# A change to a kernel

A Trainium2 kernel in Tile for eight cores. Each change is traced through the code before it is run; then its result is given, and at the end why.

## The reference

~~~python
import jax, jax.numpy as jnp
from jax import lax
import numpy as np
D_MODEL = 1024
BATCH = 1
SEQ = 1024
DEPTH = 1
SB_HEADS = 8
SB_HEAD_DIM = 64
SB_WIDTH = SB_HEADS * SB_HEAD_DIM
Q_BLOCK = 128
CONV_GROUPS = 8
CONV_GROUP_DIM = 64
CONV_WIDTH = CONV_GROUPS * CONV_GROUP_DIM
CONV_KSIZE = 3
N_BRANCHES = 2
N_GROUPS = 4
EXPERTS_PER_GROUP = 8
N_EXPERTS = N_GROUPS * EXPERTS_PER_GROUP
TOP_K_IN_GROUP = 2
D_EXPERT = 256
NORM_EPS = 1e-6
IN_SIZES = (SB_WIDTH, SB_WIDTH, SB_WIDTH, CONV_WIDTH, CONV_WIDTH, CONV_WIDTH, D_MODEL, D_MODEL)
IN_PROJ_WIDTH = sum(IN_SIZES)
IN_SPLITS = tuple(int(s) for s in np.cumsum(IN_SIZES)[:-1])
kernel_name = "hybrid_stickbreak_shortconv_hmoe"
def rms_norm(x, g):
    xf = x.astype(jnp.float32)
    y = xf * lax.rsqrt(jnp.mean(xf * xf, axis=-1, keepdims=True) + NORM_EPS)
    return (y * g.astype(jnp.float32)).astype(x.dtype)
def stick_breaking_attention(q, k, v):
    B, H, S, dh = q.shape
    n_blocks = S // Q_BLOCK
    scale = SB_HEAD_DIM ** -0.5
    kf = k.astype(jnp.float32)
    vf = v.astype(jnp.float32)
    key_pos = jnp.arange(S)
    def one_block(i):
        start = i * Q_BLOCK
        qb = lax.dynamic_slice_in_dim(q, start, Q_BLOCK, axis=2).astype(jnp.float32)
        z = jnp.einsum('bhqd,bhkd->bhqk', qb, kf) * scale
        q_pos = start + jnp.arange(Q_BLOCK)
        mask = key_pos[None, :] < q_pos[:, None]
        neg_log_1m_beta = jnp.where(mask, jax.nn.softplus(z), 0.0)
        tail = lax.cumsum(neg_log_1m_beta, axis=3, reverse=True) - neg_log_1m_beta
        a = jnp.where(mask, jnp.exp(jax.nn.log_sigmoid(z) - tail), 0.0)
        return jnp.einsum('bhqk,bhkd->bhqd', a, vf)
    out = lax.map(one_block, jnp.arange(n_blocks))
    out = jnp.transpose(out, (1, 0, 3, 2, 4)).reshape(B, S, H * dh)
    return out.astype(q.dtype)
def short_conv_mixer(b_gate, c_gate, u, conv_w):
    S = u.shape[1]
    cu = c_gate * u
    cu_pad = jnp.pad(cu, ((0, 0), (CONV_KSIZE - 1, 0), (0, 0)))
    y = conv_w[0] * cu_pad[:, 0:S]
    for j in range(1, CONV_KSIZE):
        y = y + conv_w[j] * cu_pad[:, j:j + S]
    return b_gate * y
def hierarchical_moe(h, w_rg, b_rg, w_re, b_re, w_gate, w_up, w_down):
    N = h.shape[0]
    hf = h.astype(jnp.float32)
    g_logits = hf @ w_rg.astype(jnp.float32) + b_rg.astype(jnp.float32)
    g_prob = jax.nn.softmax(g_logits, axis=-1)
    _, g_idx = lax.top_k(g_logits, 1)
    g_w = jnp.take_along_axis(g_prob, g_idx, axis=-1)
    e_logits = (hf @ w_re.astype(jnp.float32) + b_re.astype(jnp.float32)).reshape(N, N_GROUPS, EXPERTS_PER_GROUP)
    e_in_group = jnp.take_along_axis(e_logits, g_idx[:, :, None], axis=1)[:, 0]
    top_v, top_i = lax.top_k(e_in_group, TOP_K_IN_GROUP)
    top_w = jax.nn.softmax(top_v, axis=-1)
    within = jnp.sum(jax.nn.one_hot(top_i, EXPERTS_PER_GROUP, dtype=jnp.float32) * top_w[..., None], axis=1)
    combine = (jax.nn.one_hot(g_idx[:, 0], N_GROUPS, dtype=jnp.float32)[:, :, None]
               * within[:, None, :] * g_w[:, :, None]).astype(h.dtype)
    y = jnp.zeros_like(h)
    for g in range(N_GROUPS):
        sl = slice(g * EXPERTS_PER_GROUP, (g + 1) * EXPERTS_PER_GROUP)
        act = jax.nn.silu(jnp.einsum('nd,edf->nef', h, w_gate[sl])) * jnp.einsum('nd,edf->nef', h, w_up[sl])
        act = act * combine[:, g, :, None]
        y = y + jnp.einsum('nef,efd->nd', act, w_down[sl])
    return y
def setup_float32(seed: int = 0) -> dict:
    key = jax.random.key(0)
    ks = jax.random.split(key, 20)
    f32 = jnp.float32
    nrm = lambda k, shape, fan_in: jax.random.normal(k, shape, f32) * (fan_in ** -0.5)
    gain = lambda k, shape: 1.0 + 0.05 * jax.random.normal(k, shape, f32)
    return {
        "x": jax.random.normal(ks[0], (BATCH, SEQ, D_MODEL), f32),
        "norm_mix_g": gain(ks[1], (DEPTH, D_MODEL)),
        "w_in": nrm(ks[2], (DEPTH, D_MODEL, IN_PROJ_WIDTH), D_MODEL),
        "q_norm_g": gain(ks[3], (DEPTH, SB_HEAD_DIM)),
        "k_norm_g": gain(ks[4], (DEPTH, SB_HEAD_DIM)),
        "conv_w": nrm(ks[5], (DEPTH, CONV_KSIZE, CONV_WIDTH), CONV_KSIZE),
        "w_sb_branch": nrm(ks[6], (DEPTH, SB_WIDTH, D_MODEL), SB_WIDTH),
        "w_conv_branch": nrm(ks[7], (DEPTH, CONV_WIDTH, D_MODEL), CONV_WIDTH),
        "w_out": nrm(ks[8], (DEPTH, D_MODEL, D_MODEL), D_MODEL),
        "norm_ffn_g": gain(ks[9], (DEPTH, D_MODEL)),
        "w_router_group": nrm(ks[10], (DEPTH, D_MODEL, N_GROUPS), D_MODEL),
        "b_router_group": 0.01 * jax.random.normal(ks[11], (DEPTH, N_GROUPS), f32),
        "w_router_expert": nrm(ks[12], (DEPTH, D_MODEL, N_EXPERTS), D_MODEL),
        "b_router_expert": 0.01 * jax.random.normal(ks[13], (DEPTH, N_EXPERTS), f32),
        "w_gate_e": nrm(ks[14], (DEPTH, N_EXPERTS, D_MODEL, D_EXPERT), D_MODEL),
        "w_up_e": nrm(ks[15], (DEPTH, N_EXPERTS, D_MODEL, D_EXPERT), D_MODEL),
        "w_down_e": nrm(ks[16], (DEPTH, N_EXPERTS, D_EXPERT, D_MODEL), D_EXPERT),
    }
def reference_float32(x, norm_mix_g, w_in, q_norm_g, k_norm_g, conv_w, w_sb_branch, w_conv_branch,
              w_out, norm_ffn_g, w_router_group, b_router_group, w_router_expert,
              b_router_expert, w_gate_e, w_up_e, w_down_e):
    B, S, D = x.shape
    for l in range(DEPTH):
        h = rms_norm(x, norm_mix_g[l])
        proj = h @ w_in[l]
        q, k, v, c_b, c_c, c_u, g_a, g_b = jnp.split(proj, IN_SPLITS, axis=-1)
        q = rms_norm(q.reshape(B, S, SB_HEADS, SB_HEAD_DIM), q_norm_g[l]).transpose(0, 2, 1, 3)
        k = rms_norm(k.reshape(B, S, SB_HEADS, SB_HEAD_DIM), k_norm_g[l]).transpose(0, 2, 1, 3)
        v = v.reshape(B, S, SB_HEADS, SB_HEAD_DIM).transpose(0, 2, 1, 3)
        branch_a = stick_breaking_attention(q, k, v) @ w_sb_branch[l]
        branch_b = short_conv_mixer(c_b, c_c, c_u, conv_w[l]) @ w_conv_branch[l]
        merged = jax.nn.sigmoid(g_a) * branch_a + jax.nn.sigmoid(g_b) * branch_b
        x = x + merged @ w_out[l]
        h2 = rms_norm(x, norm_ffn_g[l]).reshape(B * S, D)
        y = hierarchical_moe(h2, w_router_group[l], b_router_group[l], w_router_expert[l],
                             b_router_expert[l], w_gate_e[l], w_up_e[l], w_down_e[l])
        x = x + y.reshape(B, S, D)
    return x
_drawn_inputs = setup_float32
def setup_float32(seed=0):
    import zlib
    import numpy as np
    out = dict(_drawn_inputs(seed))
    spreads = {}
    factors = {'q_norm_g': 2.741, 'k_norm_g': 3.267, 'b_router_group': 4.12, 'b_router_expert': 3.675}
    for name, (base, spread) in spreads.items():
        noise = np.random.default_rng([zlib.crc32(name.encode()), seed]).standard_normal(out[name].shape)
        drawn = base * np.exp(spread * noise) if base else spread * noise
        out[name] = __import__('jax').numpy.asarray(drawn.astype(out[name].dtype))
    for name, factor in factors.items():
        out[name] = (out[name] * factor).astype(out[name].dtype)
    return out
def setup_inputs():
    return {k: jnp.asarray(v).astype(jnp.bfloat16) for k, v in setup_float32(0).items()}
def reference(**inputs):
    out = reference_float32(**{k: v.astype(jnp.float32) for k, v in inputs.items()})
    return jax.tree.map(lambda v: v.astype(jnp.bfloat16), out)
~~~

## The kernel

This version passes the check below.

~~~python
import numpy as np
import ml_dtypes
from concourse import mybir
import concourse.bass as bass
BF = mybir.dt.bfloat16
F32 = mybir.dt.float32
U32 = mybir.dt.uint32
ACT = mybir.ActivationFunctionType
ALU = mybir.AluOpType
AX = mybir.AxisListType
GROUPS = [list(range(8))]
C = 24
HC = C // 2
NE = 4
EC = NE * C
EPS = 1e-6
BIG = 1e30
def input_shard_spec():
    cores = ("core_a", "core_b", "hbm")
    return {
        "w_gate_e": (None, cores, None, None),
        "w_up_e": (None, cores, None, None),
        "w_down_e": (None, cores, None, None),
    }
def _consts():
    i = np.arange(128)
    ident = np.eye(128)
    maskneg = np.where(i[None, :] < i[:, None], 0.0, -BIG)
    s1 = (i[None, :] == i[:, None] + 1) * 1.0
    s2 = (i[None, :] == i[:, None] + 2) * 1.0
    c1 = (i[None, :] + 128 == i[:, None] + 1) * 1.0
    c2 = (i[None, :] + 128 == i[:, None] + 2) * 1.0
    upper = (i[:, None] < i[None, :]) * 1.0
    iota32 = np.broadcast_to(np.arange(32)[None, :], (128, 32))
    iotac = np.broadcast_to(np.arange(1, C + 1)[None, :], (128, C))
    t = np.concatenate([ident, maskneg, s1, s2, c1, c2, upper, iota32, iotac], axis=1)
    return np.ascontiguousarray(t.astype(ml_dtypes.bfloat16))
def kernel(tc, ins, outs):
    nc = tc.nc
    out = outs[0]
    x_d = ins["x"][0]
    w_in = ins["w_in"][0]
    pid = nc.sync.partition_id()
    with tc.sbuf_pool(name="per", bufs=1) as per, tc.sbuf_pool(name="wk", bufs=2) as wk:
        pha_cm = tc.sbuf_pool(name="pha", bufs=1)
        pha = pha_cm.__enter__()
        wka_cm = tc.sbuf_pool(name="wka", bufs=2)
        wka = wka_cm.__enter__()
        cst_np = _consts()
        cst_d = nc.inline_tensor(cst_np, name="cst_tab")
        cst = per.tile([128, cst_np.shape[1]], BF, name="cst")
        nc.scalar.dma_start(out=cst[:], in_=cst_d[:, :])
        ident = cst[:, 0:128]
        maskneg = cst[:, 128:256]
        sh = [ident, cst[:, 256:384], cst[:, 384:512]]
        ca = [None, cst[:, 512:640], cst[:, 640:768]]
        upper = cst[:, 768:896]
        iota32 = cst[:, 896:928]
        iotac = cst[:, 928:928 + C]
        idf = per.tile([128, 128], F32, name="idf")
        nc.gpsimd.tensor_copy(idf[:], ident)
        nhalf = per.tile([128, 16], F32, name="nhalf")
        nc.gpsimd.memset(nhalf[:], -0.5)
        x_sb = pha.tile([128, 8, 1024], BF, name="x_sb")
        w1 = pha.tile([128, 8, 6, 64], BF, name="w1")
        w2 = pha.tile([128, 8, 2, 128], BF, name="w2")
        gm = per.tile([128, 8], BF, name="gm")
        for t in range(2):
            nc.sync.dma_start(out=x_sb[:, t, :], in_=x_d[t * 128:(t + 1) * 128, :])
        nc.scalar.dma_start(out=gm[:], in_=ins["norm_mix_g"][0].rearrange("(k p) -> p k", p=128))
        w1v = w_in[:, 0:3072].rearrange("(k p) (j c) -> p k j c", p=128, c=512)
        for k in range(8):
            nc.sync.dma_start(out=w1[:, k, :, :], in_=w1v[:, k, :, bass.ds(pid * 64, 64)])
        for t in range(2, 8):
            nc.sync.dma_start(out=x_sb[:, t, :], in_=x_d[t * 128:(t + 1) * 128, :])
        gq = per.tile([64, 2], BF, name="gq")
        nc.scalar.dma_start(out=gq[:, 0:1], in_=ins["q_norm_g"].rearrange("o d -> d o"))
        nc.scalar.dma_start(out=gq[:, 1:2], in_=ins["k_norm_g"].rearrange("o d -> d o"))
        cw = pha.tile([128, 3, 64], BF, name="cw")
        nc.sync.dma_start(
            out=cw[:],
            in_=ins["conv_w"][0][:, bass.ds(pid * 64, 64)].unsqueeze(0).to_broadcast([128, 3, 64]),
        )
        w2v = w_in[:, 3072:5120].rearrange("(k p) (j c) -> p k j c", p=128, c=1024)
        for j in range(2):
            nc.sync.dma_start(out=w2[:, :, j, :], in_=w2v[:, :, j, bass.ds(pid * 128, 128)])
        xo = per.tile([128, 1024], BF, name="xo")
        nc.sync.dma_start(out=xo[:], in_=x_d[bass.ds(pid * 128, 128), :])
        wbr = per.tile([128, 8, 1024], BF, name="wbr")
        nc.sync.dma_start(out=wbr[0:64, :, :], in_=ins["w_sb_branch"][0].rearrange("(h p) n -> p h n", p=64))
        nc.sync.dma_start(out=wbr[64:128, :, :], in_=ins["w_conv_branch"][0].rearrange("(h p) n -> p h n", p=64))
        wo = per.tile([128, 8, 1024], BF, name="wo")
        nc.sync.dma_start(out=wo[:], in_=ins["w_out"][0].rearrange("(k p) n -> p k n", p=128))
        wr = per.tile([128, 8, 36], BF, name="wr")
        nc.sync.dma_start(out=wr[:, :, 0:4], in_=ins["w_router_group"][0].rearrange("(k p) n -> p k n", p=128))
        nc.sync.dma_start(out=wr[:, :, 4:36], in_=ins["w_router_expert"][0].rearrange("(k p) n -> p k n", p=128))
        g2 = per.tile([128, 8], BF, name="g2")
        nc.sync.dma_start(out=g2[:], in_=ins["norm_ffn_g"][0].rearrange("(k p) -> p k", p=128))
        br = per.tile([128, 36], BF, name="br")
        nc.sync.dma_start(out=br[:, 0:4], in_=ins["b_router_group"][:, :].to_broadcast([128, 4]))
        nc.sync.dma_start(out=br[:, 4:36], in_=ins["b_router_expert"][:, :].to_broadcast([128, 32]))
        wg = per.tile([128, NE, 8, 256], BF, name="wg")
        wu = per.tile([128, NE, 8, 256], BF, name="wu")
        wd = per.tile([128, NE, 2, 1024], BF, name="wd")
        for e in range(NE):
            nc.sync.dma_start(out=wg[:, e], in_=ins["w_gate_e"][0, e].rearrange("(k p) f -> p k f", p=128))
            nc.sync.dma_start(out=wu[:, e], in_=ins["w_up_e"][0, e].rearrange("(k p) f -> p k f", p=128))
            nc.sync.dma_start(out=wd[:, e], in_=ins["w_down_e"][0, e].rearrange("(k p) n -> p k n", p=128))
        gmf = per.tile([128, 8], F32, name="gmf")
        nc.vector.tensor_copy(gmf[:], gm[:])
        gqf = per.tile([64, 2], F32, name="gqf")
        nc.vector.tensor_copy(gqf[:], gq[:])
        gqk = per.tile([64, 1], F32, name="gqk")
        nc.vector.tensor_scalar(gqk[:], gqf[:, 0:1], gqf[:, 1:2], 0.125, ALU.mult, ALU.mult)
        for k in range(8):
            nc.vector.tensor_scalar(w1[:, k], w1[:, k], gmf[:, k:k + 1], None, ALU.mult)
        ssx = per.tile([128, 8], F32, name="ssx")
        rx = per.tile([128, 8], F32, name="rx")
        xT = pha.tile([128, 8, 8, 128], BF, name="xT")
        pj = pha.tile([128, 8, 6, 64], BF, name="pj")
        qn = pha.tile([128, 8, 2, 64], BF, name="qn")
        qT = pha.tile([64, 1024], BF, name="qT")
        kT = pha.tile([64, 1024], BF, name="kT")
        sg = per.tile([128, 8, 256], BF, name="sg")
        so = per.tile([128, 8, 128], BF, name="so")
        gt = per.tile([128, 8, 256], BF, name="gt")
        ro = per.tile([128, 8, 128], BF, name="ro")
        x1 = per.tile([128, 1024], F32, name="x1")
        with tc.psum_pool(name="psz", bufs=2) as psz, tc.psum_pool(name="psm", bufs=2) as psm, \
                tc.psum_pool(name="pst", bufs=2) as pst:
            for t in range(8):
                junk = wka.tile([128, 1024], BF, name="junk")
                nc.scalar.activation(junk[:], x_sb[:, t, :], ACT.Square, accum_out=ssx[:, t:t + 1])
                nc.vector.tensor_scalar(rx[:, t:t + 1], ssx[:, t:t + 1], 1.0 / 1024, EPS, ALU.mult, ALU.add)
                nc.gpsimd.tensor_tensor(rx[:, t:t + 1], rx[:, t:t + 1], nhalf[:, 0:1], ALU.pow)
                pt = pst.tile([128, 8, 128], BF, name="pt")
                for k in range(8):
                    nc.tensor.transpose(pt[:, k, :], x_sb[:, t, k * 128:(k + 1) * 128], ident)
                nc.vector.tensor_copy(xT[:, t], pt[:])
                pp = psm.tile([128, 512], F32, name="pp")
                for k in range(8):
                    nc.tensor.matmul(pp[:, 0:384], xT[:, t, k, :], w1[:, k].rearrange("p j c -> p (j c)"),
                                     start=(k == 0), stop=(k == 7))
                nc.scalar.mul(pj[:, t].rearrange("p j c -> p (j c)"), pp[:, 0:384], rx[:, t:t + 1])
                sq = wka.tile([128, 2, 64], F32, name="sq")
                nc.gpsimd.tensor_tensor(sq[:], pj[:, t, 0:2, :], pj[:, t, 0:2, :], ALU.mult)
                sn = wka.tile([128, 2], F32, name="sn")
                nc.vector.tensor_reduce(sn[:], sq[:], AX.X, ALU.add)
                nc.vector.tensor_scalar(sn[:], sn[:], 1.0 / 64, EPS, ALU.mult, ALU.add)
                nc.gpsimd.tensor_tensor(sn[:], sn[:], nhalf[:, 0:2], ALU.pow)
                for j in range(2):
                    nc.vector.tensor_scalar(qn[:, t, j, :], pj[:, t, j, :], sn[:, j:j + 1], None, ALU.mult)
                pq = pst.tile([128, 8, 128], BF, name="pt")
                for j in range(2):
                    nc.tensor.transpose(pq[0:64, j, :], qn[:, t, j, :], ident)
                nc.scalar.mul(qT[:, t * 128:(t + 1) * 128], pq[0:64, 0, :], gqk[:, 0:1])
                nc.vector.tensor_copy(kT[:, t * 128:(t + 1) * 128], pq[0:64, 1, :])
                L = (t + 1) * 128
                zp = psz.tile([128, 1024], F32, name="zp")
                for n0 in range(0, L, 512):
                    n1 = min(L, n0 + 512)
                    last = n1 == L
                    nc.tensor.matmul(zp[:, n0:n1], qT[:, t * 128:L], kT[:, n0:n1], start=True, stop=not last)
                    if last:
                        nc.tensor.matmul(zp[:, L - 128:L], ident, maskneg, start=False, stop=True)
                omb = wka.tile([128, 1025], F32, name="omb")
                nc.gpsimd.memset(omb[:, L:L + 1], 1.0)
                nc.scalar.activation(omb[:, 0:L], zp[:, 0:L], ACT.Sigmoid, scale=-1.0)
                beta = wka.tile([128, 1024], BF, name="beta")
                nc.scalar.activation(beta[:, 0:L], zp[:, 0:L], ACT.Sigmoid)
                cex = wka.tile([128, 1024], BF, name="cex")
                nc.vector.tensor_tensor_scan(cex[:, 0:L][:, ::-1], omb[:, 1:L + 1][:, ::-1],
                                             omb[:, 1:L + 1][:, ::-1], 1.0, ALU.mult, ALU.bypass)
                am = wka.tile([128, 1024], BF, name="am")
                nc.vector.tensor_tensor(am[:, 0:L], beta[:, 0:L], cex[:, 0:L], ALU.mult)
                pa = pst.tile([128, 8, 128], BF, name="pt")
                for j in range(t + 1):
                    nc.tensor.transpose(pa[:, j, :], am[:, j * 128:(j + 1) * 128], ident)
                aT = wka.tile([128, 8, 128], BF, name="aT")
                nc.vector.tensor_copy(aT[:, 0:t + 1], pa[:, 0:t + 1])
                po = psm.tile([128, 512], F32, name="pp")
                for j in range(t + 1):
                    nc.tensor.matmul(po[0:64, 0:128], pj[:, j, 2, :], aT[:, j, :], start=(j == 0), stop=(j == t))
                nc.scalar.copy(so[0:64, t, :], po[0:64, 0:128])
            for j in range(2):
                for k in range(8):
                    nc.vector.tensor_scalar(w2[:, k, j, :], w2[:, k, j, :], gmf[:, k:k + 1], None, ALU.mult)
            for t in range(8):
                pp = psm.tile([128, 512], F32, name="pp")
                for k in range(8):
                    nc.tensor.matmul(pp[:, 0:256], xT[:, t, k, :], w2[:, k].rearrange("p j c -> p (j c)"),
                                     start=(k == 0), stop=(k == 7))
                nc.scalar.activation(sg[:, t, :], pp[:, 0:256], ACT.Sigmoid, scale=rx[:, t:t + 1])
            cu = pha.tile([128, 8, 64], BF, name="cu")
            nc.gpsimd.tensor_tensor(cu[:], pj[:, :, 4, :], pj[:, :, 5, :], ALU.mult)
            cws = pha.tile([128, 3, 8, 64], BF, name="cws")
            for j in range(3):
                nc.gpsimd.tensor_tensor(cws[:, j], cu[:], cw[:, j:j + 1, :].to_broadcast([128, 8, 64]), ALU.mult)
            py = psm.tile([128, 512], F32, name="pp")
            pyv = py[:].rearrange("p (t c) -> p t c", t=8)
            for s in range(3):
                nc.tensor.matmul(pyv, sh[s], cws[:, 2 - s], start=(s == 0), stop=False)
            for s in (1, 2):
                nc.tensor.matmul(pyv[:, 1:8, :], ca[s], cws[:, 2 - s, 0:7, :], start=False, stop=(s == 2))
            yb = pha.tile([128, 8, 64], BF, name="yb")
            nc.vector.tensor_tensor(yb[:], pyv, pj[:, :, 3, :], ALU.mult)
            pyt = pst.tile([128, 8, 128], BF, name="pt")
            for t in range(8):
                nc.tensor.transpose(pyt[64:128, t, :], yb[:, t, :], ident)
            nc.vector.tensor_copy(so[64:128], pyt[64:128])
        with tc.collective(replica_groups=GROUPS, shared_outs=[gt[:], ro[:]], sems=2) as cc:
            s0, s1 = cc.sems
            i0 = cc.remote_dma_broadcast_einops(gt[:], sg[:], remote_sem=s0, rearrange="R p S f -> S p R f")
            i1 = cc.remote_dma_broadcast_einops(ro[:], so[:], remote_sem=s1, rearrange="R p S f -> S p R f")
            cc.wait_inc(s0, i0, acquire=[gt[:]])
            cc.wait_inc(s1, i1, acquire=[ro[:]])
        wka_cm.__exit__(None, None, None)
        pha_cm.__exit__(None, None, None)
        phb_cm = tc.sbuf_pool(name="phb", bufs=1, reuse_waits="tile")
        phb = phb_cm.__enter__()
        g2f = per.tile([128, 8], F32, name="g2f")
        nc.vector.tensor_copy(g2f[:], g2[:])
        wrf = per.tile([128, 8, 36], F32, name="wrf")
        nc.gpsimd.tensor_tensor(wrf[:], wr[:], g2f[:].unsqueeze(2).to_broadcast([128, 8, 36]), ALU.mult)
        ss2 = per.tile([128, 2], F32, name="ss2")
        x1s = phb.tile([128, 1024], BF, name="x1s")
        x1T = phb.tile([128, 8, 128], F32, name="x1T")
        lg = per.tile([128, 40], F32, name="lg")
        with tc.psum_pool(name="psa", bufs=1) as psa, tc.psum_pool(name="psb", bufs=2) as psb:
            mg = phb.tile([128, 1024], BF, name="mg")
            pA = psa.tile([128, 1024], F32, name="pA")
            pB = psa.tile([128, 1024], F32, name="pB")
            for n in range(2):
                ns = slice(n * 512, (n + 1) * 512)
                for h in range(8):
                    nc.tensor.matmul(pA[:, ns], ro[0:64, h, :], wbr[0:64, h, ns], start=(h == 0), stop=(h == 7))
                    nc.tensor.matmul(pB[:, ns], ro[64:128, h, :], wbr[64:128, h, ns], start=(h == 0), stop=(h == 7))
                ma = wk.tile([128, 512], BF, name="ma")
                mb = wk.tile([128, 512], BF, name="mb")
                gv = gt[:, 4 * n:4 * n + 4, :].rearrange("p r (j c) -> p r j c", j=2)
                nc.vector.tensor_tensor(ma[:].rearrange("p (r c) -> p r c", r=4),
                                        pA[:, ns].rearrange("p (r c) -> p r c", r=4), gv[:, :, 0, :], ALU.mult)
                nc.vector.tensor_tensor(mb[:].rearrange("p (r c) -> p r c", r=4),
                                        pB[:, ns].rearrange("p (r c) -> p r c", r=4), gv[:, :, 1, :], ALU.mult)
                nc.vector.tensor_tensor(mg[:, ns], ma[:], mb[:], ALU.add)
            pm = psb.tile([128, 8, 128], BF, name="pm")
            mT = phb.tile([128, 8, 128], BF, name="mT")
            for k in range(8):
                nc.tensor.transpose(pm[:, k, :], mg[:, k * 128:(k + 1) * 128], ident)
            nc.scalar.copy(mT[:, 0:4], pm[:, 0:4])
            nc.vector.tensor_copy(mT[:, 4:8], pm[:, 4:8])
            for n in range(2):
                ns = slice(n * 512, (n + 1) * 512)
                px = psb.tile([128, 512], F32, name="px")
                for k in range(8):
                    nc.tensor.matmul(px[:], mT[:, k, :], wo[:, k, ns], start=(k == 0), stop=(k == 7))
                nc.vector.tensor_tensor(x1[:, ns], px[:], xo[:, ns], ALU.add)
                junk2 = wk.tile([128, 512], BF, name="junk2")
                nc.scalar.activation(junk2[:], x1[:, ns], ACT.Square, accum_out=ss2[:, n:n + 1])
            r2 = per.tile([128, 1], F32, name="r2")
            nc.vector.tensor_tensor(r2[:], ss2[:, 0:1], ss2[:, 1:2], ALU.add)
            nc.vector.tensor_scalar(r2[:], r2[:], 1.0 / 1024, EPS, ALU.mult, ALU.add)
            nc.gpsimd.tensor_tensor(r2[:], r2[:], nhalf[:, 0:1], ALU.pow)
            for n in range(2):
                p1 = psa.tile([128, 1024], F32, name="pA" if n == 0 else "pB")
                for k in range(4):
                    nc.tensor.transpose(p1[:, k * 128:(k + 1) * 128], x1[:, (4 * n + k) * 128:(4 * n + k + 1) * 128], idf[:])
                if n == 0:
                    nc.scalar.copy(x1T[:, 0:4], p1[:, 0:512].rearrange("p (k c) -> p k c", k=4))
                else:
                    nc.vector.tensor_copy(x1T[:, 4:8], p1[:, 0:512].rearrange("p (k c) -> p k c", k=4))
            pl = psb.tile([128, 512], F32, name="px")
            for k in range(8):
                nc.tensor.matmul(pl[:, 0:36], x1T[:, k, :], wrf[:, k, :], start=(k == 0), stop=(k == 7))
            nc.scalar.mul(x1s[:], x1[:], r2[:, 0:1])
            nc.vector.memset(lg[:, 4:8], -BIG)
            nc.vector.scalar_tensor_tensor(lg[:, 0:4], pl[:, 0:4], r2[:, 0:1], br[:, 0:4], ALU.mult, ALU.add)
            nc.vector.scalar_tensor_tensor(lg[:, 8:40], pl[:, 4:36], r2[:, 0:1], br[:, 4:36], ALU.mult, ALU.add)
        gmx = per.tile([128, 8], F32, name="gmx")
        gix = per.tile([128, 8], U32, name="gix")
        nc.vector.max(gmx[:], lg[:, 0:8])
        nc.vector.max_index(gix[:], gmx[:], lg[:, 0:8])
        gif = per.tile([128, 1], F32, name="gif")
        nc.vector.tensor_copy(gif[:], gix[:, 0:1])
        pen = per.tile([128, 4], F32, name="pen")
        nc.vector.tensor_scalar(pen[:], iota32[:, 0:4], gif[:, 0:1], -BIG, ALU.not_equal, ALU.mult)
        em = per.tile([128, 4, 8], F32, name="em")
        nc.vector.tensor_tensor(em[:], lg[:, 8:40].rearrange("p (g e) -> p g e", g=4),
                                pen[:].unsqueeze(2).to_broadcast([128, 4, 8]), ALU.add)
        emv = em[:].rearrange("p g e -> p (g e)")
        emx = per.tile([128, 8], F32, name="emx")
        eix = per.tile([128, 8], U32, name="eix")
        nc.vector.max(emx[:], emv)
        nc.vector.max_index(eix[:], emx[:], emv)
        eif = per.tile([128, 2], F32, name="eif")
        nc.vector.tensor_copy(eif[:], eix[:, 0:2])
        M1 = per.tile([128, 32], BF, name="M1")
        M2 = per.tile([128, 32], BF, name="M2")
        MM = per.tile([128, 32], BF, name="MM")
        nc.vector.tensor_scalar(M1[:], iota32, eif[:, 0:1], None, ALU.is_equal)
        nc.vector.tensor_scalar(M2[:], iota32, eif[:, 1:2], None, ALU.is_equal)
        nc.vector.tensor_tensor(MM[:], M1[:], M2[:], ALU.add)
        gd = per.tile([128, 4], F32, name="gd")
        nc.vector.tensor_scalar(gd[:], lg[:, 0:4], gmx[:, 0:1], None, ALU.subtract)
        nc.scalar.activation(gd[:], gd[:], ACT.Sigmoid, scale=-1.0)
        nc.vector.reciprocal(gd[:], gd[:])
        gw = per.tile([128, 1], F32, name="gw")
        nc.vector.tensor_reduce(gw[:], gd[:], AX.X, ALU.add)
        nc.vector.tensor_scalar(gw[:], gw[:], -4.0, None, ALU.add)
        nc.vector.reciprocal(gw[:], gw[:])
        ed = per.tile([128, 2], F32, name="ed")
        nc.vector.tensor_tensor(ed[:, 0:1], emx[:, 0:1], emx[:, 1:2], ALU.subtract)
        nc.vector.tensor_tensor(ed[:, 1:2], emx[:, 1:2], emx[:, 0:1], ALU.subtract)
        nc.scalar.activation(ed[:], ed[:], ACT.Sigmoid)
        nc.vector.tensor_scalar(ed[:], ed[:], gw[:, 0:1], None, ALU.mult)
        We = per.tile([128, 32], F32, name="We")
        nc.vector.tensor_scalar(We[:], M1[:], ed[:, 0:1], None, ALU.mult)
        nc.vector.scalar_tensor_tensor(We[:], M2[:], ed[:, 1:2], We[:], ALU.mult, ALU.add)
        P = phb.tile([128, 32, C], BF, name="P")
        Pw = phb.tile([128, 32, C], BF, name="Pw")
        CT = phb.tile([EC, 8, 128], BF, name="CT")
        sd = [phb.tile([128, 8, 4, EC], BF, name=f"sd{i}") for i in range(2)]
        rd = [phb.tile([128, 8, 4, EC], BF, name=f"rd{i}") for i in range(2)]
        with tc.psum_pool(name="psd", bufs=2) as psd, tc.psum_pool(name="psp", bufs=2) as psp:
            pc = psp.tile([128, 512], F32, name="pc")
            nc.tensor.matmul(pc[:, 0:32], upper, MM[:], start=True, stop=True)
            posm = per.tile([128, 32], BF, name="posm")
            nc.vector.scalar_tensor_tensor(posm[:], pc[:, 0:32], 1.0, MM[:], ALU.add, ALU.mult)
            nc.vector.tensor_tensor(P[:], iotac.unsqueeze(1).to_broadcast([128, 32, C]),
                                    posm[:].unsqueeze(2).to_broadcast([128, 32, C]), ALU.is_equal)
            Pf = P[:].rearrange("p e s -> p (e s)")
            for k in range(8):
                pd = psd.tile([128, 1024], F32, name="pd")
                NS = 32 * C
                nc.tensor.matmul(pd[:, 0:512], x1s[:, k * 128:(k + 1) * 128], Pf[:, 0:512], start=True, stop=True)
                nc.tensor.matmul(pd[:, 512:NS], x1s[:, k * 128:(k + 1) * 128], Pf[:, 512:NS], start=True, stop=True)
                dst = sd[k // 4][:, :, k % 4, :]
                srcv = pd[:, 0:NS].rearrange("p (r f) -> p r f", r=8)
                if k % 2 == 0:
                    nc.scalar.mul(dst, srcv, g2f[:, k:k + 1])
                else:
                    nc.vector.tensor_scalar(dst, srcv, g2f[:, k:k + 1], None, ALU.mult)
            with tc.collective(replica_groups=GROUPS, shared_outs=[rd[0][:], rd[1][:]], sems=2) as cc:
                incs = []
                for i in range(2):
                    incs.append(cc.remote_dma_broadcast_einops(
                        rd[i][:].rearrange("p r k f -> p r (k f)"), sd[i][:].rearrange("p r k f -> p r (k f)"),
                        remote_sem=cc.sems[i], rearrange="R p S f -> S p R f"))
                for i in range(2):
                    cc.wait_inc(cc.sems[i], incs[i], acquire=[rd[i][:]])
            nc.gpsimd.tensor_tensor(Pw[:], P[:], We[:].unsqueeze(2).to_broadcast([128, 32, C]), ALU.mult)
            Pwf = Pw[:].rearrange("p e s -> p (e s)")
            pct = psp.tile([128, 8, 128], BF, name="pct")
            for r in range(8):
                nc.tensor.transpose(pct[0:EC, r, :], Pwf[:, r * EC:(r + 1) * EC], ident)
            nc.vector.tensor_copy(CT[:], pct[0:EC])
        Y = phb.tile([8 * HC, 8, 1024], BF, name="Y")
        rY = phb.tile([8 * HC, 8, 1024], BF, name="rY")
        NT = 8 * C
        with tc.psum_pool(name="psg", bufs=2) as psg, tc.psum_pool(name="psy", bufs=2) as psy:
            for e in range(NE):
                pg = psg.tile([128, 2, NT], F32, name="pg")
                pu = psg.tile([128, 2, NT], F32, name="pu")
                for (pz, wz) in ((pg, wg), (pu, wu)):
                    for ft in range(2):
                        for k in range(8):
                            rhs = rd[k // 4][:, :, k % 4, e * C:(e + 1) * C].rearrange("p r (b a) -> p b r a", b=2)
                            nc.tensor.matmul(pz[:, ft, :].rearrange("p (b r a) -> p b r a", b=2, r=8),
                                             wz[:, e, k, ft * 128:(ft + 1) * 128], rhs,
                                             start=(k == 0), stop=(k == 7))
                sgm = wk.tile([128, 2, NT], F32, name="sgm")
                nc.scalar.activation(sgm[:], pg[:], ACT.Sigmoid)
                nc.vector.tensor_tensor(sgm[:], sgm[:], pg[:], ALU.mult)
                av = wk.tile([128, 2, NT], BF, name="av")
                nc.vector.tensor_tensor(av[:], sgm[:], pu[:], ALU.mult)
                for b in range(2):
                    py2 = psy.tile([128, 1024], F32, name="py2")
                    for n in range(2):
                        for ft in range(2):
                            nc.tensor.matmul(py2[0:8 * HC, n * 512:(n + 1) * 512],
                                             av[:, ft, b * 8 * HC:(b + 1) * 8 * HC],
                                             wd[:, e, ft, n * 512:(n + 1) * 512], start=(ft == 0), stop=(ft == 1))
                    nc.scalar.copy(Y[:, 2 * e + b, 0:512], py2[0:8 * HC, 0:512])
                    nc.vector.tensor_copy(Y[:, 2 * e + b, 512:1024], py2[0:8 * HC, 512:1024])
            with tc.collective(replica_groups=GROUPS, shared_outs=[rY[:]], sems=1) as cc:
                inc = cc.remote_dma_broadcast_einops(rY[:], Y[:], remote_sem=cc.sems[0],
                                                     rearrange="R (S a) b n -> S (b a) R n", sizes={"a": HC})
                cc.wait_inc(cc.sems[0], inc, acquire=[rY[:]])
        fin = phb.tile([128, 1024], BF, name="fin")
        ev = phb.tile([128, 8, 1024], BF, name="ev")
        with tc.psum_pool(name="psf", bufs=2) as psf:
            for n in range(2):
                ns = slice(n * 512, (n + 1) * 512)
                pf = psf.tile([128, 512], F32, name="pf")
                for r in range(8):
                    nc.tensor.matmul(pf[:], CT[:, r, :], rY[:, r, ns], start=(r == 0), stop=(r == 7))
                nc.vector.tensor_tensor(fin[:, ns], pf[:], x1[:, ns], ALU.add)
        with tc.collective(replica_groups=GROUPS, shared_outs=[ev[:]], sems=1) as cc:
            inc = cc.remote_dma_broadcast_einops(ev[:], fin[:], remote_sem=cc.sems[0], repeat="R p f -> S p R f")
            cc.wait_inc(cc.sems[0], inc, acquire=[ev[:]])
        nc.sync.dma_start(out=out[0].rearrange("(r p) f -> p r f", p=128), in_=ev[:])
        phb_cm.__exit__(None, None, None)
~~~

## The check

Each version is built for the chip and then run in the instruction-level simulator with its race detector on. The run must end, and the outputs must be finite and agree with the reference within bounds. A version can fail by a data race, a semaphore race, a deadlock, NaN or inf, wrong values, a read of memory that it has not written, or a refusal by the build. The simulator fills memory that was never written with NaN and refuses most reads of bytes that still belong to an earlier tile. Tile gives a tile its slot at its first write; tiles of one tag take their slots in the order in which the code first writes them, while other ready work may be reordered; a deadlock over slots is found when the kernel is built. The race detector takes semaphore waits and drains, with what follows from them, as order. Queue order serves between TensorE's matmuls and transposes, except in the row-tile case below; on another engine it does not order a compute instruction's write after an earlier compute instruction's read, whatever the distance. It also counts as data races, when nothing orders them, two engines on one PSUM bank and 32-partition quadrant, reads included; two matmuls from different row tiles of one tiling mode into one bank and quadrant; and two Pool instructions in which different Q7 cores both read or both write the same 16 partitions, the cores being counted from each operand's start partition. A wait on an engine's compute instruction covers its earlier compute instructions. Most reads of SBUF or PSUM bytes last written under another tensor's name are refused, padding included.

## Change 1, to the kernel above

~~~diff
--- before.py
+++ after.py
@@ -62,28 +62,30 @@
         nhalf = per.tile([128, 16], F32, name="nhalf")
         nc.gpsimd.memset(nhalf[:], -0.5)
         x_sb = pha.tile([128, 8, 1024], BF, name="x_sb")
-        w1 = pha.tile([128, 8, 6, 64], BF, name="w1")
-        w2 = pha.tile([128, 8, 2, 128], BF, name="w2")
+        wq = pha.tile([128, 8, 3, 64], BF, name="wq")
+        w2 = pha.tile([128, 8, 448], BF, name="w2")
         gm = per.tile([128, 8], BF, name="gm")
-        for t in range(2):
-            nc.sync.dma_start(out=x_sb[:, t, :], in_=x_d[t * 128:(t + 1) * 128, :])
+        nc.sync.dma_start(out=x_sb[:, 0, :], in_=x_d[0:128, :])
         nc.scalar.dma_start(out=gm[:], in_=ins["norm_mix_g"][0].rearrange("(k p) -> p k", p=128))
-        w1v = w_in[:, 0:3072].rearrange("(k p) (j c) -> p k j c", p=128, c=512)
-        for k in range(8):
-            nc.sync.dma_start(out=w1[:, k, :, :], in_=w1v[:, k, :, bass.ds(pid * 64, 64)])
-        for t in range(2, 8):
+        for j in range(3):
+            nc.sync.dma_start(out=wq[:, :, j, :],
+                              in_=w_in[:, bass.ds(pid * 64 + 512 * j, 64)].rearrange("(k p) c -> p k c", p=128))
+        for t in range(1, 8):
             nc.sync.dma_start(out=x_sb[:, t, :], in_=x_d[t * 128:(t + 1) * 128, :])
         gq = per.tile([64, 2], BF, name="gq")
         nc.scalar.dma_start(out=gq[:, 0:1], in_=ins["q_norm_g"].rearrange("o d -> d o"))
         nc.scalar.dma_start(out=gq[:, 1:2], in_=ins["k_norm_g"].rearrange("o d -> d o"))
+        for j in range(3):
+            nc.sync.dma_start(out=w2[:, :, j * 64:(j + 1) * 64],
+                              in_=w_in[:, bass.ds(pid * 64 + 1536 + 512 * j, 64)].rearrange("(k p) c -> p k c", p=128))
+        for j in range(2):
+            nc.sync.dma_start(out=w2[:, :, 192 + j * 128:192 + (j + 1) * 128],
+                              in_=w_in[:, bass.ds(pid * 128 + 3072 + 1024 * j, 128)].rearrange("(k p) c -> p k c", p=128))
         cw = pha.tile([128, 3, 64], BF, name="cw")
         nc.sync.dma_start(
             out=cw[:],
             in_=ins["conv_w"][0][:, bass.ds(pid * 64, 64)].unsqueeze(0).to_broadcast([128, 3, 64]),
         )
-        w2v = w_in[:, 3072:5120].rearrange("(k p) (j c) -> p k j c", p=128, c=1024)
-        for j in range(2):
-            nc.sync.dma_start(out=w2[:, :, j, :], in_=w2v[:, :, j, bass.ds(pid * 128, 128)])
         xo = per.tile([128, 1024], BF, name="xo")
         nc.sync.dma_start(out=xo[:], in_=x_d[bass.ds(pid * 128, 128), :])
         wbr = per.tile([128, 8, 1024], BF, name="wbr")
@@ -109,15 +111,13 @@
         gmf = per.tile([128, 8], F32, name="gmf")
         nc.vector.tensor_copy(gmf[:], gm[:])
         gqf = per.tile([64, 2], F32, name="gqf")
-        nc.vector.tensor_copy(gqf[:], gq[:])
         gqk = per.tile([64, 1], F32, name="gqk")
-        nc.vector.tensor_scalar(gqk[:], gqf[:, 0:1], gqf[:, 1:2], 0.125, ALU.mult, ALU.mult)
-        for k in range(8):
-            nc.vector.tensor_scalar(w1[:, k], w1[:, k], gmf[:, k:k + 1], None, ALU.mult)
         ssx = per.tile([128, 8], F32, name="ssx")
+        ms = per.tile([128, 8], F32, name="ms")
         rx = per.tile([128, 8], F32, name="rx")
         xT = pha.tile([128, 8, 8, 128], BF, name="xT")
-        pj = pha.tile([128, 8, 6, 64], BF, name="pj")
+        vv = pha.tile([128, 8, 64], BF, name="vv")
+        pj = pha.tile([128, 8, 3, 64], BF, name="pj")
         qn = pha.tile([128, 8, 2, 64], BF, name="qn")
         qT = pha.tile([64, 1024], BF, name="qT")
         kT = pha.tile([64, 1024], BF, name="kT")
@@ -126,85 +126,128 @@
         gt = per.tile([128, 8, 256], BF, name="gt")
         ro = per.tile([128, 8, 128], BF, name="ro")
         x1 = per.tile([128, 1024], F32, name="x1")
-        with tc.psum_pool(name="psz", bufs=2) as psz, tc.psum_pool(name="psm", bufs=2) as psm, \
-                tc.psum_pool(name="pst", bufs=2) as pst:
-            for t in range(8):
+        with tc.psum_pool(name="pst", bufs=2) as pst, tc.psum_pool(name="psq", bufs=1) as psq, \
+                tc.psum_pool(name="psz", bufs=2) as psz, tc.psum_pool(name="psg0", bufs=1) as psg0, \
+                tc.psum_pool(name="pso", bufs=1) as pso, tc.psum_pool(name="psn", bufs=1) as psn:
+            qp = {}
+            ams = {}
+            def stage_t(t):
                 junk = wka.tile([128, 1024], BF, name="junk")
                 nc.scalar.activation(junk[:], x_sb[:, t, :], ACT.Square, accum_out=ssx[:, t:t + 1])
-                nc.vector.tensor_scalar(rx[:, t:t + 1], ssx[:, t:t + 1], 1.0 / 1024, EPS, ALU.mult, ALU.add)
-                nc.gpsimd.tensor_tensor(rx[:, t:t + 1], rx[:, t:t + 1], nhalf[:, 0:1], ALU.pow)
                 pt = pst.tile([128, 8, 128], BF, name="pt")
                 for k in range(8):
                     nc.tensor.transpose(pt[:, k, :], x_sb[:, t, k * 128:(k + 1) * 128], ident)
-                nc.vector.tensor_copy(xT[:, t], pt[:])
-                pp = psm.tile([128, 512], F32, name="pp")
+                nc.vector.tensor_copy(xT[:, t, 0:5], pt[:, 0:5])
+                nc.scalar.copy(xT[:, t, 5:8], pt[:, 5:8])
+                if t % 2 == 1:
+                    ts = slice(t - 1, t + 1)
+                    nc.vector.tensor_scalar(ms[:, ts], ssx[:, ts], 1.0 / 1024, EPS, ALU.mult, ALU.add)
+                    nc.gpsimd.tensor_tensor(rx[:, ts], ms[:, ts], nhalf[:, 0:2], ALU.pow)
+            def stage_q(t):
+                if t % 2 == 0:
+                    qp[t // 2] = psq.tile([128, 2, 192], F32, name="qp")
+                pp = qp[t // 2]
                 for k in range(8):
-                    nc.tensor.matmul(pp[:, 0:384], xT[:, t, k, :], w1[:, k].rearrange("p j c -> p (j c)"),
+                    nc.tensor.matmul(pp[:, t % 2, :], xT[:, t, k, :], wq[:, k].rearrange("p j c -> p (j c)"),
                                      start=(k == 0), stop=(k == 7))
-                nc.scalar.mul(pj[:, t].rearrange("p j c -> p (j c)"), pp[:, 0:384], rx[:, t:t + 1])
-                sq = wka.tile([128, 2, 64], F32, name="sq")
-                nc.gpsimd.tensor_tensor(sq[:], pj[:, t, 0:2, :], pj[:, t, 0:2, :], ALU.mult)
-                sn = wka.tile([128, 2], F32, name="sn")
+            def stage_n(u):
+                pp = qp[u]
+                ts = slice(2 * u, 2 * u + 2)
+                qk = wka.tile([128, 2, 2, 64], F32, name="qk")
+                qkv = qk[:].rearrange("p t j c -> p t (j c)")
+                nc.scalar.copy(qkv, pp[:, :, 0:128])
+                for i in range(2):
+                    nc.scalar.mul(vv[:, 2 * u + i, :], pp[:, i, 128:192], rx[:, 2 * u + i:2 * u + i + 1])
+                sq = wka.tile([128, 2, 2, 64], F32, name="sq")
+                nc.gpsimd.tensor_tensor(sq[:], qk[:], qk[:], ALU.mult)
+                sn = wka.tile([128, 2, 2], F32, name="sn")
                 nc.vector.tensor_reduce(sn[:], sq[:], AX.X, ALU.add)
-                nc.vector.tensor_scalar(sn[:], sn[:], 1.0 / 64, EPS, ALU.mult, ALU.add)
-                nc.gpsimd.tensor_tensor(sn[:], sn[:], nhalf[:, 0:2], ALU.pow)
-                for j in range(2):
-                    nc.vector.tensor_scalar(qn[:, t, j, :], pj[:, t, j, :], sn[:, j:j + 1], None, ALU.mult)
-                pq = pst.tile([128, 8, 128], BF, name="pt")
-                for j in range(2):
-                    nc.tensor.transpose(pq[0:64, j, :], qn[:, t, j, :], ident)
-                nc.scalar.mul(qT[:, t * 128:(t + 1) * 128], pq[0:64, 0, :], gqk[:, 0:1])
-                nc.vector.tensor_copy(kT[:, t * 128:(t + 1) * 128], pq[0:64, 1, :])
+                em_ = wka.tile([128, 2], F32, name="em_")
+                nc.vector.tensor_scalar(em_[:], ms[:, ts], 64.0 * EPS, None, ALU.mult)
+                nc.vector.tensor_tensor(sn[:], sn[:], em_[:].unsqueeze(2).to_broadcast([128, 2, 2]), ALU.add)
+                nc.gpsimd.tensor_tensor(sn[:], sn[:], nhalf[:, 0:4].rearrange("p (a b) -> p a b", a=2), ALU.pow)
+                nc.vector.tensor_tensor(qn[:, ts], qk[:], sn[:].unsqueeze(3).to_broadcast([128, 2, 2, 64]), ALU.mult)
+                pq = psn.tile([64, 2, 2, 128], BF, name="pq")
+                for i in range(2):
+                    for j in range(2):
+                        nc.tensor.transpose(pq[:, j, i, :], qn[:, 2 * u + i, j, :], ident)
+                cs = slice(u * 256, (u + 1) * 256)
+                nc.scalar.mul(qT[:, cs], pq[:, 0].rearrange("p i c -> p (i c)"), gqk[:, 0:1])
+                nc.vector.tensor_copy(kT[:, cs], pq[:, 1].rearrange("p i c -> p (i c)"))
+            def stage_z(t):
                 L = (t + 1) * 128
-                zp = psz.tile([128, 1024], F32, name="zp")
+                omb = wka.tile([128, 1024], F32, name="omb")
                 for n0 in range(0, L, 512):
                     n1 = min(L, n0 + 512)
                     last = n1 == L
-                    nc.tensor.matmul(zp[:, n0:n1], qT[:, t * 128:L], kT[:, n0:n1], start=True, stop=not last)
+                    zp = psz.tile([128, 512], F32, name="zp")
+                    nc.tensor.matmul(zp[:, 0:n1 - n0], qT[:, t * 128:L], kT[:, n0:n1], start=True, stop=not last)
                     if last:
-                        nc.tensor.matmul(zp[:, L - 128:L], ident, maskneg, start=False, stop=True)
-                omb = wka.tile([128, 1025], F32, name="omb")
-                nc.gpsimd.memset(omb[:, L:L + 1], 1.0)
-                nc.scalar.activation(omb[:, 0:L], zp[:, 0:L], ACT.Sigmoid, scale=-1.0)
-                beta = wka.tile([128, 1024], BF, name="beta")
-                nc.scalar.activation(beta[:, 0:L], zp[:, 0:L], ACT.Sigmoid)
-                cex = wka.tile([128, 1024], BF, name="cex")
-                nc.vector.tensor_tensor_scan(cex[:, 0:L][:, ::-1], omb[:, 1:L + 1][:, ::-1],
-                                             omb[:, 1:L + 1][:, ::-1], 1.0, ALU.mult, ALU.bypass)
+                        nc.tensor.matmul(zp[:, L - 128 - n0:L - n0], ident, maskneg, start=False, stop=True)
+                    nc.scalar.activation(omb[:, n0:n1], zp[:, 0:n1 - n0], ACT.Sigmoid, scale=-1.0)
+                cum = wka.tile([128, 1025], F32, name="cum")
+                nc.gpsimd.memset(cum[:, L:L + 1], 1.0)
+                nc.vector.tensor_tensor_scan(cum[:, 0:L][:, ::-1], omb[:, 0:L][:, ::-1],
+                                             omb[:, 0:L][:, ::-1], 1.0, ALU.mult, ALU.bypass)
                 am = wka.tile([128, 1024], BF, name="am")
-                nc.vector.tensor_tensor(am[:, 0:L], beta[:, 0:L], cex[:, 0:L], ALU.mult)
+                nc.gpsimd.tensor_tensor(am[:, 0:L], cum[:, 1:L + 1], cum[:, 0:L], ALU.subtract)
+                ams[t] = am
+            def stage_v(t):
+                am = ams[t]
                 pa = pst.tile([128, 8, 128], BF, name="pt")
                 for j in range(t + 1):
                     nc.tensor.transpose(pa[:, j, :], am[:, j * 128:(j + 1) * 128], ident)
                 aT = wka.tile([128, 8, 128], BF, name="aT")
-                nc.vector.tensor_copy(aT[:, 0:t + 1], pa[:, 0:t + 1])
-                po = psm.tile([128, 512], F32, name="pp")
+                h = (t + 1) // 2
+                nc.vector.tensor_copy(aT[:, 0:t + 1 - h], pa[:, 0:t + 1 - h])
+                if h:
+                    nc.scalar.copy(aT[:, t + 1 - h:t + 1], pa[:, t + 1 - h:t + 1])
+                po = pso.tile([64, 128], F32, name="po")
                 for j in range(t + 1):
-                    nc.tensor.matmul(po[0:64, 0:128], pj[:, j, 2, :], aT[:, j, :], start=(j == 0), stop=(j == t))
-                nc.scalar.copy(so[0:64, t, :], po[0:64, 0:128])
-            for j in range(2):
+                    nc.tensor.matmul(po[:], vv[:, j, :], aT[:, j, :], start=(j == 0), stop=(j == t))
+                nc.scalar.copy(so[0:64, t, :], po[:])
+            def stage_f(t):
+                pp = psg0.tile([128, 448], F32, name="pg0")
                 for k in range(8):
-                    nc.vector.tensor_scalar(w2[:, k, j, :], w2[:, k, j, :], gmf[:, k:k + 1], None, ALU.mult)
-            for t in range(8):
-                pp = psm.tile([128, 512], F32, name="pp")
-                for k in range(8):
-                    nc.tensor.matmul(pp[:, 0:256], xT[:, t, k, :], w2[:, k].rearrange("p j c -> p (j c)"),
-                                     start=(k == 0), stop=(k == 7))
-                nc.scalar.activation(sg[:, t, :], pp[:, 0:256], ACT.Sigmoid, scale=rx[:, t:t + 1])
+                    nc.tensor.matmul(pp[:], xT[:, t, k, :], w2[:, k, :], start=(k == 0), stop=(k == 7))
+                nc.vector.tensor_scalar(pj[:, t].rearrange("p j c -> p (j c)"), pp[:, 0:192], rx[:, t:t + 1],
+                                        None, ALU.mult)
+                nc.scalar.activation(sg[:, t, :], pp[:, 192:448], ACT.Sigmoid, scale=rx[:, t:t + 1])
+            for st in range(15):
+                if st == 1:
+                    for k in range(8):
+                        nc.vector.tensor_scalar(wq[:, k], wq[:, k], gmf[:, k:k + 1], None, ALU.mult)
+                    nc.vector.tensor_copy(gqf[:], gq[:])
+                    nc.vector.tensor_scalar(gqk[:], gqf[:, 0:1], gqf[:, 1:2], 8.0, ALU.mult, ALU.mult)
+                if st < 8:
+                    stage_t(st)
+                if 0 <= st - 1 < 8:
+                    stage_q(st - 1)
+                if st - 2 in (1, 3, 5, 7):
+                    stage_n((st - 2) // 2)
+                if st == 4:
+                    for k in range(8):
+                        nc.vector.tensor_scalar(w2[:, k], w2[:, k], gmf[:, k:k + 1], None, ALU.mult)
+                if 0 <= st - 4 < 8:
+                    stage_z(st - 4)
+                if 0 <= st - 6 < 8:
+                    stage_v(st - 6)
+                if 0 <= st - 5 < 8:
+                    stage_f(st - 5)
             cu = pha.tile([128, 8, 64], BF, name="cu")
-            nc.gpsimd.tensor_tensor(cu[:], pj[:, :, 4, :], pj[:, :, 5, :], ALU.mult)
+            nc.vector.tensor_tensor(cu[:], pj[:, :, 1, :], pj[:, :, 2, :], ALU.mult)
             cws = pha.tile([128, 3, 8, 64], BF, name="cws")
             for j in range(3):
-                nc.gpsimd.tensor_tensor(cws[:, j], cu[:], cw[:, j:j + 1, :].to_broadcast([128, 8, 64]), ALU.mult)
-            py = psm.tile([128, 512], F32, name="pp")
+                nc.vector.tensor_tensor(cws[:, j], cu[:], cw[:, j:j + 1, :].to_broadcast([128, 8, 64]), ALU.mult)
+            py = psg0.tile([128, 512], F32, name="pg0")
             pyv = py[:].rearrange("p (t c) -> p t c", t=8)
             for s in range(3):
                 nc.tensor.matmul(pyv, sh[s], cws[:, 2 - s], start=(s == 0), stop=False)
             for s in (1, 2):
                 nc.tensor.matmul(pyv[:, 1:8, :], ca[s], cws[:, 2 - s, 0:7, :], start=False, stop=(s == 2))
             yb = pha.tile([128, 8, 64], BF, name="yb")
-            nc.vector.tensor_tensor(yb[:], pyv, pj[:, :, 3, :], ALU.mult)
-            pyt = pst.tile([128, 8, 128], BF, name="pt")
+            nc.vector.tensor_tensor(yb[:], pyv, pj[:, :, 0, :], ALU.mult)
+            pyt = psn.tile([128, 8, 128], BF, name="pq")
             for t in range(8):
                 nc.tensor.transpose(pyt[64:128, t, :], yb[:, t, :], ident)
             nc.vector.tensor_copy(so[64:128], pyt[64:128])
~~~

### Trace

1. The hunks, in order.
 - Loads: `w1` becomes `wq` [128,8,3,64]; `w2` becomes [128,8,448]. Both load from dynamic column slices of `w_in`.
 - Setup: the `gqf`, `gqk` and weight-scaling instructions move into the stage loop. New tiles are `ms` and `vv`; `pj` shrinks to three parts.
 - PSUM pools become `pst`, `psq`, `psz`, `psg0`, `pso`, `psn`.
 - The loop is split into `stage_t/q/n/z/v/f` over `range(15)`.
 - The q/k norm runs on unscaled projections; attention uses differences of `cum`.
 - The convolution products move to VectorE; `py` and `pyt` take tags `pg0` and `pq`.

2. Loads. For j=0..2, `wq[:, :, j, :]` takes columns pid*64+512j, so q, k, v. `w2` columns 0:192 take pid*64+1536+512j (c_b, c_c, c_u), and 192:448 take pid*128+3072+1024j (the gates). Each source slice of 64 or 128 columns becomes [128,8,64] or [128,8,128], matching its destination. `pj` parts 0, 1, 2 are then b, c, u. `cu` uses 1 and 2, `yb` uses 0. `sg` keeps its (j c) order. The indices agree.

3. PSUM. `pt`: 8*128*2 = 2048 B, two banks. `qp`: 384*4 = 1536 B, one. `zp`: two. `pg0`: one, since `py` needs 2048 B. `po`: one. `pq`: 1024 B, and `pyt` 2048 B under the same tag, one. The total is 8 banks of 8.

4. SBUF in bytes, each tile rounded up to 32. `per` comes to 106048 and `wk` to 5376*2 = 10752. `pha`: 16384+3072+7168+384+16384+1024+3072+2048+2048+2048+1024+3072+1024 = 58752. `wka`: (2048+1024+1024+32+32+4096+4128+2048+2048)*2 = 32960. The sum is 208512. The Trainium skill's SBUF page gives about 208 KiB usable, so about 4,300 remain. It fits.

5. Stage order. `stage_q(0)` runs at st=1, after the `wq` scaling. `stage_n(u)` runs at st=2u+3, after `stage_q(2u+1)` at 2u+2. `stage_z(t)` at t+4 needs `qT`/`kT` through t: t=0 needs n(0) at st=3 and z(0) is st=4; t=7 needs n(3) at st=9 and z(7) is st=11. `stage_v(7)` is st=13, `stage_f(7)` is st=12. `w2` is scaled at st=4, before f(0) at st=5. `rx` for an odd/even pair is written in `stage_t` of the odd one, ahead of n and f. Every read follows its write in code.

6. Can `qp` deadlock? `psq` has one slot, and at st=3 `stage_q(2)` first writes `qp[1]` while `stage_n(0)`, which reads `qp[0]`, is written later in the code. The slot is claimed at the matmul. It waits for n(0)'s `nc.scalar.copy` and the two `nc.scalar.mul`. Those need q(0), q(1) and `rx`, none of which needs q(2). ScalarE can therefore run them first, and no cycle exists.

7. Can `am` deadlock? At st=6, z(2) writes a third `am` before v(0) reads `am[0]`, with two slots. The subtract waits for v(0)'s transposes. They need `am[0]`, a `pt` slot (freed by the copies of earlier `pt` tiles), and later `aT` and `po`. The `pt` order is t(6), v(0), t(7), v(1), and so on; t(6) frees its slot through VectorE and ScalarE copies. Nothing there needs z(2). At st=11, z(7) waits on v(5), which needs only `am[5]`, already written. `cum`, `omb` and `zp` are freed forward along z itself. The slot graph stays acyclic.

8. Does the second `start=True` in `qp`'s bank spoil the even group? Per the Trainium skill's PSUM page it clears bits, not data. The even group's eight matmuls precede it in code, both groups are full-row tiles writing one tile's bank, and TensorE writes land in issue order. If they interleaved, sums would break. That needs the scheduler to pass same-bank writes of one tile, which Tile orders by queue. This closes on that bank ordering.

9. PSUM sharing: `xT[:, t, 0:5]` on VectorE and `5:8` on ScalarE read one bank; so do the `aT` halves, the two `pq` evacuations and f's pair. Each pair is within one tile, and Tile serializes two engines on a bank of one tensor. `zp` mixes a K=64 and a K=128 matmul, which are different modes, not two row tiles of one.

10. Norm algebra. With raw q, normalized q = rx*q/sqrt(rx²S/64+EPS) = 8q/sqrt(S+64*EPS*ms), because ms = 1/rx². `em_` is 64*EPS*ms. Both q and k lack the factor 8, so 64*0.125 = 8.0, as in `gqk`. The shapes [128,2,2] and the broadcast to [128,2,2,64] match.

11. Attention. `cum[:, L]` is 1 and `cum[i]` is the product of omb[j] for j>=i, so `cum[i+1]-cum[i]` = (1-omb[i])*prod(j>i), the wanted weight. A masked key gives omb=1 and weight 0. The fp32 difference loses about 1e-7 absolute, small before bf16. For L=640 the chunks are 0:512 and 512:640, and the mask lands at 0:128; for L=512 it lands at 384:512. Every `omb` column below L is written.

12. `cum` slot reuse: could Pool's memset for t+2 race with Pool's subtract for t? The memset writes column (t+3)*128, while the subtract reads through column (t+1)*128. The bytes are disjoint. The overlapping writer is the VectorE scan of t+2, and Tile's slot release depends on the Pool reader. Pool operands start at partition 0 and lie in SBUF, so each core keeps its own 16 partitions and no PSUM rule is touched.

13. The rest. For t=0, h=0 and VectorE copies block 0; for t=7, 0:4 and 4:8 cover everything. `pyt[64:128]` is written by eight transposes before its copy. `py` reuses `pg0` after f(7)'s readers.

14. Weighing: no fault was followed to a failure. The riskiest accesses are `qp[u+1]` in a single slot, closed by n(u) not depending on q(2u+2), and the paired accumulation groups in that bank, closed by TensorE order. The forecast is a pass.

Verdict before the run: it passes the check (chance of passing: 84 in 100).

### Result

The version passed the check.

## Why change 1 passed

A near version gave wrong values:

~~~text
AssertionError: relative error 3.238180e-01 > 2e-2
assert 0.32381800835508995 < 0.02
~~~

From that version to this one:

~~~diff
--- before.py
+++ after.py
@@ -219,5 +219,5 @@
                         nc.vector.tensor_scalar(wq[:, k], wq[:, k], gmf[:, k:k + 1], None, ALU.mult)
                     nc.vector.tensor_copy(gqf[:], gq[:])
-                    nc.vector.tensor_scalar(gqk[:], gqf[:, 0:1], gqf[:, 1:2], 0.125, ALU.mult, ALU.mult)
+                    nc.vector.tensor_scalar(gqk[:], gqf[:, 0:1], gqf[:, 1:2], 8.0, ALU.mult, ALU.mult)
                 if st < 8:
                     stage_t(st)
~~~

The riskiest point is the new q/k normalisation. The old code took the mean with `1.0 / 64` and put the attention scale 64 ** -0.5 = 0.125 into `gqk`. The new `stage_n` computes `sn` as (S + 64·EPS·ms)^-0.5 from raw projections, where S is the sum of squares over 64 columns.

Since rx = ms^-0.5, the reference value is q·rx/(rx²·S/64 + EPS)^0.5 = 8q/(S + 64·EPS·ms)^0.5. `qn` therefore lacks a factor 8 for q and another for k. `kT` is copied unscaled, so `gqk` on `qT` must restore both along with the scale: 8·8·0.125 = 8.0, which is what `nc.vector.tensor_scalar(gqk[:], gqf[:, 0:1], gqf[:, 1:2], 8.0, ALU.mult, ALU.mult)` holds.

The near version differs only in that constant. With 0.125 every unmasked score is 64 times too small, so the sigmoids lie nearer 0.5 and the weights nearer the input-independent halving series. Everything stays finite, and the run reports only `relative error 3.238180e-01 > 2e-2`. The rule comes from the code and the reference algebra; no skill page is needed. The passing kernel before the change was protected by its `1.0 / 64` mean, which makes 0.125 right there.

On a chip. No chip run of this version is shown, and a pass in the simulator leaves that open.

The trace in hindsight. Step 10 decided it: it derives 8q/sqrt(S+64*EPS*ms), finds both q and k short by 8, and gets "64*0.125 = 8.0". The near run supports exactly that line. Steps 3 and 4 recount correctly: 8 banks, 208512 B, about 4,300 B left.

Step 7 is false in "v(5), which needs only `am[5]`": `stage_v(5)` also reads `vv` blocks 0 to 5 and needs `pt`, `aT` and `po` slots. None of these waits on z(7), so its conclusion stands.

The pass settles the doubts over the single `qp` slot and the `am` slots, since the build found no deadlock, and over the paired groups in the `qp` bank, since the values agreed in the simulator.

To carry over. When a normalisation is rewritten from a mean to a sum and its scaling is folded into a later constant, derive the factor each operand lost and check that the constant restores the product of them, here 8·8·0.125.
